# A change to a kernel

A Trainium2 kernel in Tile. Each change is traced through the code before it is run; then its result is given, and at the end why.

## The inputs

From the reference program:

~~~python
D_MODEL = 1024
BATCH = 1
SEQ = 1024
DEPTH = 1
DEC_BATCH = 8
DEC_SEQ = 4
PAST_LEN = 4096
PAGE_SIZE = 128
N_HEADS_A = 8
N_KV_A = 2
HD_A = 64
GROUP_A = N_HEADS_A // N_KV_A
WINDOW = 128
BLOCK = WINDOW
ROPE_THETA = 500000.0
ROPE_DIM = HD_A // 4
N_HEADS_R = 4
DK_R = 128
DV_R = 256
RET_CHUNK = 128
RET_THETA = 10000.0
D_FF = 3 * D_MODEL
CONV_W = 3
EPS = 1e-6
NEG_INF = -1e30
Q_A = N_HEADS_A * HD_A
KV_A = N_KV_A * HD_A
QK_R = N_HEADS_R * DK_R
V_R = N_HEADS_R * DV_R
D_IN = Q_A + 2 * KV_A + 2 * QK_R + 2 * V_R + 2 * D_MODEL
kernel_name = 'hybrid_swa_sink_retention_convffn_step'
_drawn_inputs = setup_inputs
def setup_inputs(seed: int = 0) -> dict:
    key = jax.random.key(seed)
    ks = jax.random.split(key, 20)
    F2 = 2 * D_FF
    def nrm(k, shape, scale):
        return jax.random.normal(k, shape, jnp.float32) * scale
    return {
        'x_prompt': nrm(ks[0], (BATCH, SEQ, D_MODEL), 1.0),
        'x_sample': nrm(ks[1], (DEC_BATCH, DEC_SEQ, D_MODEL), 1.0),
        'cache_k': nrm(ks[2], (DEPTH, DEC_BATCH, WINDOW, N_KV_A, HD_A), 1.0),
        'cache_v': nrm(ks[3], (DEPTH, DEC_BATCH, WINDOW, N_KV_A, HD_A), 1.0),
        'state_ret': nrm(ks[4], (DEPTH, DEC_BATCH, N_HEADS_R, DK_R, DV_R), 0.3),
        'state_conv': nrm(ks[5], (DEPTH, DEC_BATCH, CONV_W - 1, F2), 1.0),
        'w_in': nrm(ks[6], (DEPTH, D_MODEL, D_IN), D_MODEL ** -0.5),
        'attn_sinks': nrm(ks[7], (DEPTH, N_HEADS_A), 0.5),
        'w_a_proj': nrm(ks[8], (DEPTH, Q_A, D_MODEL), Q_A ** -0.5),
        'w_r_proj': nrm(ks[9], (DEPTH, V_R, D_MODEL), V_R ** -0.5),
        'w_o': nrm(ks[10], (DEPTH, D_MODEL, D_MODEL), D_MODEL ** -0.5),
        'g_pre_mix': 1.0 + nrm(ks[11], (DEPTH, D_MODEL), 0.05),
        'g_post_mix': 1.0 + nrm(ks[12], (DEPTH, D_MODEL), 0.05),
        'g_pre_ffn': 1.0 + nrm(ks[13], (DEPTH, D_MODEL), 0.05),
        'g_post_ffn': 1.0 + nrm(ks[14], (DEPTH, D_MODEL), 0.05),
        'w_up': nrm(ks[15], (DEPTH, D_MODEL, F2), D_MODEL ** -0.5),
        'conv_w': nrm(ks[16], (DEPTH, CONV_W, F2), CONV_W ** -0.5),
        'conv_b': nrm(ks[17], (DEPTH, F2), 0.01),
        'w_down': nrm(ks[18], (DEPTH, D_FF, D_MODEL), D_FF ** -0.5),
    }
def setup_inputs(seed=0):
    import zlib
    import numpy as np
    out = dict(_drawn_inputs(seed))
    spreads = {}
    factors = {'attn_sinks': 22.64, 'conv_b': 6.899}
    for name, (base, spread) in spreads.items():
        noise = np.random.default_rng([zlib.crc32(name.encode()), seed]).standard_normal(out[name].shape)
        drawn = base * np.exp(spread * noise) if base else spread * noise
        out[name] = __import__('jax').numpy.asarray(drawn.astype(out[name].dtype))
    for name, factor in factors.items():
        out[name] = (out[name] * factor).astype(out[name].dtype)
    return out
~~~

## The kernel

This version passes the check below. Parts that the changes do not touch are left out, as marked.

~~~python
import itertools
import numpy as np
from contextlib import ExitStack
import concourse.bass as bass
import concourse.tile as tile
from concourse import mybir
from concourse.masks import make_identity
F32 = mybir.dt.float32
F32R = mybir.dt.float32r
U32 = mybir.dt.uint32
AF = mybir.ActivationFunctionType
ALU = mybir.AluOpType
AX = mybir.AxisListType
PSUM = bass.MemoryType.PSUM
DRAM = bass.MemoryType.DRAM
P = 128
D = 1024
KD = D // P
SEQ = 1024
NB = 8
DB, DS = 8, 4
NS = DB * DS
T = NS + SEQ
SMP = 8
CHUNKS = [(0, 288), (288, 384), (672, 384)]
CTILES = [(8, 0, 1), (2, 3, 4), (5, 6, 7)]
LCHUNKS = [(0, 416), (416, 384), (800, 256)]
LTILES = [(8, 0, 1, 2), (3, 4, 5), (6, 7)]
PAST = 4096
DFF = 3072
F2 = 2 * DFF
NPAIR = DFF // P
SLICE = 4
EPS = 1e-6
NEG = -1e30
Q0, K0, V0, QR0, KR0, VR0, GR0, GA0, GM0 = (
    0, 512, 640, 768, 1280, 1792, 2816, 3840, 4864)
GAMMA = [1.0 - 2.0 ** (-5 - h) for h in range(4)]
DK_SCALE = 128.0 ** -0.5
def rows(tt):
    return NS if tt == SMP else P
def cols(tt):
    return slice(0, NS) if tt == SMP else slice(NS + P * tt, NS + P * tt + P)
def constants():
    f = np.float32
    pos = np.concatenate([np.tile(PAST + np.arange(DS), DB), np.arange(SEQ)]).astype(f)
    half = 8
    inv = (f(1) / np.power(500000.0, np.arange(half) / half).astype(f)).astype(f)
    ang = (pos[None, :] * inv[:, None]).astype(f)
    ca, sa = np.cos(ang).astype(f), np.sin(ang).astype(f)
    acos, asin = np.concatenate([ca, ca]), np.concatenate([-sa, sa])
    lin = np.concatenate([np.arange(63, dtype=f) * f(1 / 63), np.ones(1, f)])
    ang = (f(1) / np.power(1e4, lin.astype(np.float64)).astype(f)).astype(f)
    ang = np.repeat(ang, 2)
    th = (pos[None, :] * ang[:, None]).astype(f)
    rcos, rsin = np.cos(th).astype(f), np.sin(th).astype(f)
    rsin[0::2] *= f(-1)
    i = np.arange(P)
    up = np.zeros((P, 2, P), np.uint32)
    up[:, :, :] = (i[None, None, :] > i[:, None, None])
    tri = np.zeros((P, 1, P), f)
    tri[:, 0, :] = i[:, None] <= i[None, :]
    smask = np.full((P, T), NEG, f)
    dmask = np.zeros((P, 4, 2, P), f)
    oeps = np.ones((P, 2, 4), f)
    kdec = np.zeros((P, 2, 4), f)
    bm = np.zeros((P, DB), f)
    for b in range(DB):
        for t in range(DS):
            for g in range(4):
                r = g * NS + b * DS + t
                smask[r, b * P + t + 1:(b + 1) * P] = 0
                smask[r, DB * P + DS * b:DB * P + DS * b + t + 1] = 0
                bm[r, b] = 1
    for h in range(4):
        g = np.float64(GAMMA[h])
        dmask[:, h, 0, :] = np.where(i[:, None] <= i[None, :],
                                     (g ** -(i + 1.0) * DK_SCALE)[:, None], 0)
        oeps[:, 0, h] = EPS * g ** (-2.0 * (i + 1.0))
        kdec[:, 0, h] = g ** (127.0 - i) * DK_SCALE
        t = i % DS
        oeps[:, 1, h] = EPS * g ** (-2.0 * (t + 1.0))
        kdec[:, 1, h] = g ** (3.0 - t) * DK_SCALE
        for r in range(P):
            j = r % NS
            dmask[r, h, 1, j:(j // DS + 1) * DS] = g ** -(j % DS + 1.0) * DK_SCALE
    return dict(acos=acos, asin=asin, rcos=rcos, rsin=rsin, up=up, tri=tri, smask=smask,
                dmask=dmask, oeps=oeps, kdec=kdec, bm=bm)
A_SHUF = [i + 8 if i < 8 else (i - 8 if i < 16 else i) for i in range(32)]
R_SHUF = [i ^ 1 for i in range(32)]
NPRE = 3
N_T = 16
NGA = 2
NGR = 4
NG1 = 1
NLAST = 2
A11, A12, A22, S1, S2, S3, S4 = range(7)
PORD = (A11, A12, S2, S3, A22, S1, S4)
HW = T // 4
ROWS_A22 = [(0, NS), (NS, P), (NS + P, HW - NS - P), (2 * HW + 8, P), (2 * HW + 8 + P, P)]
ROWS_S4 = [(HW, P), (HW + P, P), (2 * HW - 8, 16)]
LASTP = [(0, 136, [(3 * HW, 8), (3 * HW + 8, P)]), (136, 128, [(3 * HW + 136, P)])]
NU = 6 * DB
UW = NU + 2 + SEQ
def trunk(ctx, tc, I, O):
    nc = tc.nc
    mult, add, sub = ALU.mult, ALU.add, ALU.subtract
    V, S, G, TE = nc.vector, nc.scalar, nc.gpsimd, nc.tensor
    ld, st = nc.sync, nc.gpsimd
    def pool(name, bufs=1, stack=None, side="right", **kw):
        if stack is not None:
            kw.update(side=side, reuse_waits="tile")
        return (stack or ctx).enter_context(tc.tile_pool(name=name, bufs=bufs, **kw))
    w_in, w_up, w_down = I["w_in"][0], I["w_up"][0], I["w_down"][0]
    w_o, w_a, w_r = I["w_o"][0], I["w_a_proj"][0], I["w_r_proj"][0]
    xp, xs_in = I["x_prompt"][0], I["x_sample"].rearrange("b t d -> (b t) d")
    dram = pool("dram", space=DRAM)
    gm_d = dram.tile([2 * KD, P, T], F32, name="gm_d")
    a_d = dram.tile([KD, P, T], F32, name="a_d")
    z_d = dram.tile([4, P, 7, 2, HW], F32, name="z_d")
    r_d = dram.tile([4, 1, P, KD, 2 * P], F32, name="r_d")
    new_d = dram.tile([2, NS, P], F32, name="new_d")
    qk_d = dram.tile([4, 2, P, T], F32, name="qk_d")
    gr_d = dram.tile([4, 2, P, T], F32, name="gr_d")
    b12_d = dram.tile([2, P, 4, HW], F32, name="b12_d")
    v_d = dram.tile([4, NB + 1, P, 256], F32, name="v_d")
    x2_d = dram.tile([NB + 1, P, D], F32, name="x2_d")
    h_d = dram.tile([NPAIR, P, T], F32, name="h_d")
    t_d = dram.tile([NPAIR // 2, P, 4, 2, HW], F32, name="t_d")
    s_d = dram.tile([4, 3, P, KD, 2 * P], F32, name="s_d")
    cst = pool("cst")
    sml = pool("sml", 4)
    wraw = pool("wraw", 2)
    wsp = pool("wsp", 3)
    x_stack, t_stack, ps_stack, tr_stack, at_stack = (ExitStack() for _ in range(5))
    xpool = pool("xpool", stack=x_stack, side="left")
    tpool = pool("tpool", N_T, stack=t_stack, side="left")
    def ppool(name, bufs, stack):
        return pool(name, bufs, stack=stack, side="left", space=PSUM)
    def small_pools():
        return [ppool(n, b, ps_stack) for n, b in (("pmm", 2), ("pa", 3), ("pb", 2), ("pc1", 1))]
    pmm, pa, pb, pc1 = small_pools()
    def TT(name, shape=(P, T), dt=F32):
        return tpool.tile(list(shape), dt, name=name, tag="T")
    gt_stack, rt_stack, ph_stack = ExitStack(), ExitStack(), ExitStack()
    gpool = pool("gpool", 2, stack=gt_stack)
    rpool = pool("rpool", 3, stack=rt_stack)
    def RT(name):
        return rpool.tile([P, 384], F32, name=name, tag="rope")
    def GT(name):
        return gpool.tile([P, 384], F32, name=name, tag="stage")
    def pin(ins):
        tc.keep_in_program_order(ins)
    PIN = [False]
    def pinned(ins):
        if PIN[0]:
            pin(ins)
    def psum(pl, tag, dt=F32):
        return pl.tile([P, 512], dt, name="ps_" + tag, tag=tag)
    def ps_mm():
        return psum(pmm, "mm")
    def ps_a(dt=F32):
        return psum(pa, "a", dt)
    def ps_b(dt=F32):
        return psum(pb, "b", dt)
    def ps_c(dt=F32):
        return psum(pc1, "c", dt)
    def ps_8(j=0):
        return psum(p8, "mt"[j])
    def ps_t():
        return ps_8(1)
    ident = cst.tile([P, P], F32, name="ident")
    make_identity(nc, ident)
    mhalf = cst.tile([P, 16], F32, name="mhalf")
    G.memset(mhalf, -0.5)
    X = (xpool.tile([P, KD, T], F32R, name="xh"), xpool.tile([P, KD, T], F32R, name="xl"))
    def f32(ap):
        return ap.bitcast(F32)
    def ew(eng, out, in0, in1, op):
        if eng is V:
            pinned(V.scalar_tensor_tensor(out=out, in0=in0, scalar=1.0, in1=in1, op0=mult, op1=op))
        else:
            eng.tensor_tensor(out=out, in0=in0, in1=in1, op=op)
    def split(hi, lo, src, eng=None):
        pinned(S.copy(out=hi, in_=src))
        ew(eng or V, lo, src, f32(hi), sub)
    def weights(k, n, parts, where=None, eng=None, later=None):
        raw = wraw.tile([P, k, n], F32, name="w_raw", tag="raw")
        for dst, src in parts:
            ld.dma_start(out=dst(raw), in_=src)
        if where is not None:
            tag = {"tag": "T"} if where is tpool else {"bufs": 2}
            hi = where.tile([P, k, n], F32R, name="w_hiT", **tag)
            lo = where.tile([P, k, n], F32R, name="w_loT", **tag)
        else:
            hi = wsp.tile([P, k, n], F32R, name="w_hi", tag="hi")
            lo = wsp.tile([P, k, n], F32R, name="w_lo", tag="lo")
        if later is not None:
            later.append(lambda: pinned(S.copy(out=hi, in_=raw)))
            later.append(lambda: ew(eng or V, lo, raw, f32(hi), sub))
            return hi, lo
        S.copy(out=hi, in_=raw)
        ew(eng or V, lo, raw, f32(hi), sub)
        return hi, lo
    def wcols(w, c0, n, r0=0, k=KD, **kw):
        src = w[r0:r0 + k * P, c0:c0 + n].rearrange("(k p) n -> p k n", p=P)
        return weights(k, n, [(lambda r: r, src)], **kw)
    def mm3(ps, wh, wl, xh, xl, start, stop, **kw):
        TE.matmul(ps, wh, xh, start=start, stop=False, **kw)
        TE.matmul(ps, wh, xl, start=False, stop=False, **kw)
        TE.matmul(ps, wl, xh, start=False, stop=stop, **kw)
    def sample_cols(t):
        for i in range(2):
            G.tensor_copy(out=t[:, :, NS * i:NS * i + NS], in_=X[i][:, :, 0:NS])
    def actX(k, c0, n):
        return X[0][:, k, c0:c0 + n], X[1][:, k, c0:c0 + n]
    def gemm_chunk(w, act, c0, n, nk=KD, n0=0, ps=None):
        wh, wl = w
        ps = ps_mm() if ps is None else ps
        for k in range(nk):
            xh, xl = act(k, c0, n)
            mm3(ps[:, :n], wh[:, k, n0:n0 + P], wl[:, k, n0:n0 + P], xh, xl, k == 0, k == nk - 1)
        return ps[:, :n]
    def gemm(w, act, evac, nk=KD, n0=0):
        for ci, (c0, n) in enumerate(CHUNKS):
            evac(ci, c0, n, gemm_chunk(w, act, c0, n, nk, n0))
    def rsqrt_mean(ss, n, r, c, eps=EPS):
        ms = sml.tile([P, 16], F32, name="ms")
        pinned(V.tensor_scalar(out=ms[:r, :c], in0=ss, scalar1=1.0 / n, scalar2=eps, op0=mult, op1=add))
        rs = sml.tile([P, 16], F32, name="rs")
        G.tensor_tensor(out=rs[:r, :c], in0=ms[:r, :c], in1=mhalf[:r, :c], op=ALU.pow)
        return rs[:r, :c]
    def quad_sums(w, d, m, pt, kk, q):
        q = q[:, :, :2 * P]
        for u in range(2):
            r0, c0 = 1024 * pt + 512 * kk, (m + 4 * u) * P
            pin(ld.dma_start(out=q[:, :, u * P:u * P + P],
                             in_=w[r0:r0 + 512, c0:c0 + P].rearrange("(k p) n -> p k n", p=P)))
        a11, a12, a21, a22 = (q[:, r::2, u * P:u * P + P] for u in range(2) for r in range(2))
        ew(V, a22, a21, a22, add)
        ew(V, a21, a11, a21, sub)
        ew(V, a11, a22, a11, sub)
        ew(V, a12, a12, a11, sub)
        st.dma_start(out=d[m, pt, :, 4 * kk:4 * kk + 4], in_=q)
    def down_sums(n, q):
        quad_sums(w_down, s_d, n // 6, n // 2 % 3, n % 2, q)
    def quad_weights(raw, w, d, p, c, pt):
        for e in range(2):
            m = 2 * c + e
            if p in (A11, A12, A22):
                v = w[1024 * pt:1024 * pt + 1024].rearrange("(k r p) n -> r p k n", r=2, p=P)
                src = v[p != A11, :, :, (m + 4 * (p == A22)) * P:(m + 4 * (p == A22) + 1) * P]
            else:
                r, u = {S2: (0, 0), S4: (1, 0), S3: (0, 1), S1: (1, 1)}[p]
                src = d[m, pt, :, r::2, u * P:u * P + P]
            ld.dma_start(out=raw[:, 4 * e:4 * e + 4], in_=src)
        hi = wsp.tile([P, KD, P], F32R, name="w_hi", tag="hi")
        lo = wsp.tile([P, KD, P], F32R, name="w_lo", tag="lo")
        split(hi, lo, raw)
        return hi, lo
    NSPL = [0]
    wx = {}
    def w_split(src, eng):
        NSPL[0] += 1
        if NSPL[0] % 7 == 0:
            t = wx["sum"].tile([P, 8, P], F32R, name="w7x")
        else:
            t = wsp.tile([P, 8, P], F32R, name="w7", tag=("hi", "lo")[NSPL[0] % 7 % 2])
        S.copy(out=t[:, 0:4], in_=src)
        ew(eng, t[:, 4:8], src, f32(t)[:, 0:4], sub)
        return t
    NRAW = [0]
    def pair_weights(w, c0, c1):
        r = []
        for c in (c0, c1):
            NRAW[0] += 1
            raw = (wx["raw"] if NRAW[0] % 3 == 0 else wraw).tile([P, KD, P], F32, name="w_raw", tag="raw")
            ld.dma_start(out=raw, in_=w[:, c:c + P].rearrange("(k p) n -> p k n", p=P))
            r.append(raw)
        return r[0][:, 0:4], r[0][:, 4:8], r[1][:, 0:4], r[1][:, 4:8]
    def pair_split(ws):
        a11, a12, a21, a22 = ws
        s1, s2 = [wx["sum"].tile([P, 4, P], F32, name="s%d" % q) for q in range(2)]
# ... lines 284 to 294 left out
    def quad(j, r, half, a, b):
        c = (2 * j + half) * HW
        return [f32(x)[:, 4 * r:4 * r + 4, c + a:c + b] for x in X]
    def combos(j, a, b, tiles):
        b11, b12, b21, b22 = (quad(j, r, half, a, b) for r in range(2) for half in range(2))
        t2, t3, t = [x[:, :, a:b] for x in tiles]
        ew(V, t3, b22[0], b12[0], sub)
        ew(V, t, b22[1], b12[1], sub)
        ew(V, t3, t3, t, add)
        ew(V, t2, t3, b11[0], add)
        ew(V, t2, t2, b11[1], add)
        ew(V, t, b21[0], t2, sub)
        ew(V, t, t, b21[1], add)
    def t1(j, out, t2, eng):
        b22 = quad(j, 1, 1, 0, HW)
        ew(eng, out, b22[0], t2, sub)
        ew(eng, out, out, b22[1], add)
    def b12_X(j):
        c = (2 * j + 1) * HW
        return X[0][:, 0:4, c:c + HW], X[1][:, 0:4, c:c + HW]
    def xop(ex, p, j, k):
        if (p, j) in ex:
            return ex[p, j][0][:, k], ex[p, j][1][:, k]
        r, half = {A11: (0, 0), A12: (1, 0), S1: (0, 1), S4: (1, 1)}[p]
        c = (2 * j + half) * HW
        return X[0][:, 4 * r + k, c:c + HW], X[1][:, 4 * r + k, c:c + HW]
    def seven(ws, ex, bank, dst, evict, after=None, prime=False):
        banks = {}
        def product(p, j, t):
            b, first = {A11: (0, True), A12: (0, False), S2: (1, False), S3: (1, False),
                        A22: (1, False), S1: (2, True), S4: (2, False)}[p]
            if (j, b) not in banks:
                banks[j, b] = bank(j, b)[:, :HW]
                if b == 1:
                    if prime:
                        TE.matmul(banks[j, 1], t[:, 0], xop(ex, p, j, 0)[0], start=True, stop=True)
                    S.copy(out=banks[j, 1], in_=banks[j, 0])
            ps = banks[j, b]
            for k in range(4):
                xh, xl = xop(ex, p, j, k)
                mm3(ps, t[:, k], t[:, 4 + k], xh, xl, first and k == 0, k == 3,
                    skip_group_check=not first)
            c12, c22 = dst(0, j, 1), dst(1, j, 1)
            if p == S2:
                S.copy(out=c12, in_=ps)
            elif p == A12:
                evict(0, j, 0, ps)
            elif p == S3:
                S.copy(out=c22, in_=ps)
                V.tensor_tensor(out=c22, in0=banks[j, 2], in1=c22, op=add)
            elif p == A22:
                evict(1, j, 0, ps)
            elif p == S4:
                V.tensor_tensor(out=c12, in0=ps, in1=c12, op=add)
        for p, t in zip((A11, S1, S2, A12, S3, A22, S4), ws):
            for j in range(2):
                product(p, j, t)
            if after is not None:
                after(p)
    def project_v(h, xs8, eng):
        wv = [wcols(w_in, VR0 + 256 * h, 256, 512 * i, 4) for i in range(2)]
        for tt in list(range(NB)) + [SMP]:
            ps = ps_mm()[:, :256]
            c = cols(tt)
# ... lines 359 to 367 left out
            if tt == SMP:
                S.copy(out=t, in_=ps[32:64])
                V.tensor_tensor(out=t, in0=ps[0:32], in1=t, op=add)
            elif eng is V:
                V.tensor_copy(out=t, in_=ps)
            else:
                S.copy(out=t, in_=ps)
            st.dma_start(out=v_d[h, tt, :rows(tt)], in_=t)
    def load_x(dst, tt):
        return ld.dma_start(out=dst, in_=xs_in if tt == SMP else xp[tt * P:(tt + 1) * P, :])
    def to_X(src, tt, psf, qs=None):
        n, c = rows(tt), cols(tt)
        per = min(KD, 512 // n)
        for q in range(KD // per) if qs is None else qs:
            ps = psf()
            for k in range(per):
                TE.transpose(ps[:, k * n:(k + 1) * n],
                             src[:, (per * q + k) * P:(per * q + k + 1) * P], ident[:n, :n])
            v = ps[:, :per * n].rearrange("p (k t) -> p k t", k=per)
            split(X[0][:, per * q:per * q + per, c], X[1][:, per * q:per * q + per, c], v)
    def bcast(vec, name):
        t = TT(name, (P, D))
        ld.dma_start(out=t, in_=vec.partition_broadcast(P))
        return t
    def rope(ps, c0, n, mask, cosT, sinT, out):
        sh = RT("sh")
        V.stream_shuffle(sh[:, :n], ps, mask)
        t1 = RT("t1") if out is None else out
        V.tensor_tensor(out=t1[:, :n], in0=ps, in1=cosT[:, c0:c0 + n], op=mult)
        V.tensor_tensor(out=sh[:, :n], in0=sh[:, :n], in1=sinT[:, c0:c0 + n], op=mult)
        V.tensor_tensor(out=t1[:, :n], in0=t1[:, :n], in1=sh[:, :n], op=add)
        return t1[:, :n]
    def norm_load(tt):
        xt = (TT("xt", (P, D)) if tt in (SMP, 0, 1) else p0.tile([P, D], F32, name="xt", bufs=2))[:rows(tt)]
        pin(load_x(xt, tt))
        return xt
    def norm_square(xt):
        n = xt.shape[0]
        xn = p0.tile([P, D], F32, name="xn", bufs=3)[:n]
        ss = sml.tile([P, 1], F32, name="ss")[:n]
        pinned(S.activation(xn, xt, AF.Square, accum_out=ss))
        return xn, ss
    def norm_scale(xn, xt, r, g, n=slice(0, D)):
        pinned(V.scalar_tensor_tensor(out=xn[:, n], in0=xt[:, n], scalar=r, in1=g, op0=mult, op1=mult))
    def norm_in(tt, xt=None):
        n = rows(tt)
        xt = norm_load(tt) if xt is None else xt
        xn, ss = norm_square(xt)
        norm_scale(xn, xt, rsqrt_mean(ss, D, n, 1), g_pre[:n])
        PIN[0] = False
        to_X(xn, tt, ps_a)
    attp = pool("attp", 1, stack=at_stack)
    p0 = pool("p0", 1, stack=ph_stack)
    g_row = p0.tile([1, D], F32, name="g_row")
    one = p0.tile([1, P], F32, name="one")
# ... lines 423 to 426 left out
    g_pre = p0.tile([P, D], F32, name="g_pre")
# ... lines 428 to 431 left out
    kv8 = attp.tile([P, 2, 2, P], F32, name="kv8")
    kT8 = attp.tile([P, NS], F32, name="kT8")
    qs8 = attp.tile([P, 2, 4, NS], F32, name="qs8")
# ... lines 435 to 469 left out
    def q_weights(j, **kw):
        def src(c0):
            return w_in[:, c0:c0 + 64].rearrange("(k p) n -> p k n", p=P)
        return weights(KD, P, [(lambda r: r[:, :, 0:64], src(64 * j)),
                               (lambda r: r[:, :, 64:128], src(256 + 64 * j))], **kw)
    def ev_q(j):
        def ev(ci, c0, n, ps):
            t = rope(ps, c0, n, A_SHUF, acos, asin, None)
            for v in range(2):
                a, b = halves[v], halves[1 - v]
                q = qS[j][v]
                S.activation(q[a, c0:c0 + n], t[a], AF.Copy, scale=0.125)
                V.scalar_tensor_tensor(out=q[b, c0:c0 + n], in0=t[a], scalar=0.125,
                                       in1=f32(q[a, c0:c0 + n]), op0=mult, op1=sub)
                if ci == 0:
                    S.activation(qs8[a, v, j, :], t[a, 0:NS], AF.Copy, scale=0.125)
        return ev
    def ev_gm(m):
        def ev(ci, c0, n, ps):
            t = GT("gstage")[:, :n]
            S.copy(out=t, in_=ps)
            st.dma_start(out=gm_d[m, :, c0:c0 + n], in_=t)
        return ev
# ... lines 493 to 506 left out
    def gain(hf):
        pin(S.copy(out=g_pre[:, hs[hf]], in_=gps[hf]))
# ... lines 509 to 540 left out
    def AT(name, shape, dt=F32, **kw):
        return ap.tile(list(shape), dt, name=name, **kw)
# ... lines 543 to 565 left out
    def attn_pair(jp, blk):
# ... lines 567 to 581 left out
        negm = sml.tile([P, 4], F32, name="negm")
        V.tensor_reduce(out=negm, in_=comb, axis=AX.X, op=ALU.max, negate=True)
        den = sml.tile([P, 4], F32, name="den")
# ... lines 585 to 597 left out
            for s in range(2):
                V.tensor_tensor(out=pc[:, s], in0=f32(ph[:, s]), in1=tri.broadcast_to([P, 4, P]), op=mult)
        po = ps_c().rearrange("p (v g q) -> p v g q", v=2, g=2)
        tmp = AT("pvt", (P, 2, P))
        for v in range(2):
            ops = [(vS[v][:, blk - 1, :], ph), (dS[v][:, blk - 1, :], pc)] if blk else [(vS[v][:, 0, :], ph)]
            for i, (w, pr) in enumerate(ops):
                for s in range(2):
                    TE.matmul(po[:, v], w, pr[:, s, 2 * v:2 * v + 2, :],
                              start=i == 0 and s == 0, stop=i == len(ops) - 1 and s == 1)
            a, b = halves[v], halves[1 - v]
            S.copy(out=tmp[a], in_=po[b, v])
            V.tensor_tensor(out=tmp[a], in0=po[a, v], in1=tmp[a], op=add)
        for jj in range(2):
            split(qS[2 * jp + jj][0][:, c], qS[2 * jp + jj][1][:, c], tmp[:, jj])
    for j in range(2, 4):
        qS.append([TT("qS%d%d" % (j, v), dt=F32R) for v in range(2)])
    for blk in range(NB):
        attn_pair(0, blk)
    for m in range(NG1):
        gemm(wcols(w_in, GA0 + m * P, P), actX, ev_gm(m))
    for j in (2, 3):
        gemm(q_weights(j), actX, ev_q(j))
    for blk in range(NB):
        attn_pair(1, blk)
    for m in range(NG1, NGA):
        gemm(wcols(w_in, GA0 + m * P, P), actX, ev_gm(m))
    smask, cvt, ckT = TT("smask"), TT("cvt", (P, DB, P)), TT("ckT", (P, DB * P))
    ld.dma_start(out=smask, in_=I["smask"])
    ld.dma_start(out=cvt, in_=I["cache_v"][0].rearrange("b r k d -> r b (k d)"))
    ld.dma_start(out=ckT, in_=I["ckT"])
    o8 = AT("o8", (P, P), tag="o8")
    pT9 = AT("pT9", (P, P), tag="pvt")
    G.memset(pT9, 0.0)
    for v in range(2):
        sc = TT("sc", (P, T + 1))
        lq = qs8[:, v].rearrange("p g t -> p (g t)")
        for c0, n, rhs in ((0, 512, ckT[:, 0:512]), (512, 512, ckT[:, 512:]), (SEQ, NS, kT8)):
            ps = ps_a()
            TE.matmul(ps[:, :n], lq, rhs, start=True, stop=True)
            V.tensor_tensor(out=sc[:, c0:c0 + n], in0=ps[:, :n], in1=smask[:, c0:c0 + n], op=add)
        G.tensor_copy(out=sc[:, T:], in_=sinkc[:, v:v + 1])
        negm = sml.tile([P, 1], F32, name="negm8")
        V.tensor_reduce(out=negm, in_=sc, axis=AX.X, op=ALU.max, negate=True)
        den = sml.tile([P, 4], F32, name="den")[:, :1]
        S.activation(sc, sc, AF.Exp, bias=negm, accum_out=den)
        V.reciprocal(out=den, in_=den)
        V.tensor_scalar(out=sc, in0=sc, scalar1=den, scalar2=None, op0=mult)
        pT = AT("pT", (P, DB, P), tag="pc", bufs=2)
        for q in range(2):
            ps = ps_b()
            for i in range(4):
                TE.transpose(ps[:, i * P:(i + 1) * P], sc[:, (4 * q + i) * P:(4 * q + i + 1) * P], ident)
            S.copy(out=pT[:, 4 * q:4 * q + 4, :], in_=ps.rearrange("p (b q) -> p b q", q=P))
        ps = ps_b()
        TE.transpose(ps[:NS, :P], sc[:, SEQ:T], ident)
        S.copy(out=pT9[:NS, :], in_=ps[:NS, :P])
        a = halves[v]
        po = ps_c()
        for b in range(DB):
            TE.matmul(po[a, :P], cvt[:, b, a], pT[:, b, :], start=b == 0, stop=False)
        TE.matmul(po[a, :P], kv8[:, 1, 1, a], pT9, start=False, stop=True)
        S.copy(out=o8[a], in_=po[a, :P])
    for j in range(4):
        split(qS[j][0][:, 0:NS], qS[j][1][:, 0:NS], o8[:, NS * j:NS * j + NS])
    x8v = AT("x8v", (P, KD, 2 * NS), F32R, tag="ph", bufs=2)
    sample_cols(x8v)
    for h in range(2):
        project_v(h, x8v, V)
    ph_stack.close()
    at_stack.close()
    p2 = pool("p2", 1, stack=ph_stack)
    wx["sum"] = wx["raw"] = p2
    def SG(name):
        return p2.tile([P, T], F32, name=name, tag="stg", bufs=5)
    def quarters(t):
        return t.rearrange("p (k x) -> p k x", k=4)
    rcos, rsin = TT("rcos"), TT("rsin")
    ld.dma_start(out=rcos, in_=I["rcos"])
    ld.dma_start(out=rsin, in_=I["rsin"])
    def actA(k, c0, n):
        return qS[k][0][:, c0:c0 + n], qS[k][1][:, c0:c0 + n]
    def attn_proj(mm):
        def src(r0):
            return w_a[r0:r0 + 256, 256 * mm:256 * mm + 256].rearrange("(g d) n -> d g n", d=64)
        w = weights(4, 256, [(lambda r: r[0:64], src(0)), (lambda r: r[64:128], src(256))])
        for half in range(2):
            m = 2 * mm + half
            gt = SG("gm")
            if m < NGA:
                ld.dma_start(out=gt, in_=gm_d[m])
                S.activation(gt, gt, AF.Sigmoid)
            for c0, n in CHUNKS[1:] + CHUNKS[:1]:
                ps = gemm_chunk(w, actA, c0, n, 4, half * P)
                if m < NGA:
                    V.tensor_tensor(out=gt[:, c0:c0 + n], in0=ps, in1=gt[:, c0:c0 + n], op=mult)
                else:
                    S.copy(out=gt[:, c0:c0 + n], in_=ps)
            st.dma_start(out=(a_d if m < NGA else gm_d)[m], in_=gt)
    ex1 = {}
    def x_sums(j):
        b12 = b12_X(j)
        sv = quarters(SG("sv"))
        ew(V, sv, f32(b12[0]), f32(b12[1]), add)
        st.dma_start(out=b12_d[j], in_=sv)
        t2, t3, t = tiles = [quarters(SG("ts")) for _ in range(3)]
        combos(j, 0, HW, tiles)
        u1 = quarters(SG("ts"))
        t1(j, u1, t2, V)
        split(*b12, u1)
        for p, src in ((S2, t2), (S3, t3), (A22, t)):
            ex1[p, j] = [TT("ex", (P, 4, HW), F32R) for _ in range(2)]
            split(*ex1[p, j], src)
    attn_proj(0)
    attn_proj(1)
    x_sums(0)
    attn_proj(2)
    attn_proj(3)
    x_sums(1)
    ps_stack.close()
    p6 = ppool("p6", 1, ps_stack)
    def in_bank(j, b):
        return psum(p6, "j%db%d" % (j, b))
    def post_qk(h):
        def post(out):
            for i, o in enumerate(out):
                sh = SG("sh")
                V.stream_shuffle(sh, o, R_SHUF)
                ew(V, o, o, rcos, mult)
                ew(V, sh, sh, rsin, mult)
                ew(V, o, o, sh, add)
                st.dma_start(out=qk_d[h, i], in_=o)
        return post
    def post_gate(h):
        def post(out):
            for e, o in enumerate(out):
                S.activation(o, o, AF.Silu)
                st.dma_start(out=gr_d[h, e], in_=o)
        return post
    def post_ga(m0):
        def post(out):
            for m, o in enumerate(out, m0):
                y = SG("ya")
                ld.dma_start(out=y, in_=gm_d[m])
                S.activation(o, o, AF.Sigmoid)
                ew(V, o, o, y, mult)
                st.dma_start(out=a_d[m], in_=o)
        return post
    def post_gm(m0):
        def post(out):
            for m, o in enumerate(out, m0):
                st.dma_start(out=gm_d[KD + m], in_=o)
        return post
    pairs = []
    for h in range(4):
        pairs += [(QR0 + P * h, KR0 + P * h, post_qk(h)),
                  (GR0 + 256 * h, GR0 + 256 * h + P, post_gate(h))]
    pairs += [(GA0 + m * P, GA0 + m * P + P, post_ga(m)) for m in range(NGA, KD, 2)]
    pairs += [(GM0 + m * P, GM0 + m * P + P, post_gm(m)) for m in range(0, NGR, 2)]
    def in_ahead(n):
        ws = pair_split(pair_weights(w_in, *pairs[n][:2]))
        return itertools.chain([next(ws) for _ in range(NPRE)], ws)
    def in_pair(ws, first):
        out = [SG("pair") for _ in range(2)]
        def dst(u, j, half):
            c = (2 * j + half) * HW
            return out[u][:, c:c + HW]
        seven(ws, ex1, in_bank, dst, lambda u, j, half, ps: S.copy(out=dst(u, j, half), in_=ps),
              prime=first)
        return out
    ws = in_ahead(0)
    for n, (_, _, post) in enumerate(pairs):
        out = in_pair(ws, n == 0)
        if n + 1 < len(pairs):
            ws = in_ahead(n + 1)
        post(out)
        if n < 8:
            quad_sums(w_r, r_d, n // 2, 0, n % 2, quarters(SG("q")))
        elif n < 12:
            down_sums(12 + n, quarters(SG("q")))
    for j in range(2):
        sv = quarters(SG("sv"))
        ld.dma_start(out=sv, in_=b12_d[j])
        split(*b12_X(j), sv)
    ps_stack.close()
    pmm, pa, pb, pc1 = small_pools()
    for nm in "kv":
        pin(st.dma_start(out=O[nm + "_sample"][0].rearrange("b r k d -> b r (k d)")[:, 0:P - DS, :],
                         in_=I["cache_" + nm][0].rearrange("b r k d -> b r (k d)")[:, DS:P, :]))
    ph_stack.close()
    rp = pool("rp", 1, stack=ph_stack)
    def ST(name, shape, dt=F32, **kw):
        return rp.tile(list(shape), dt, name=name, **kw)
    oeps = ST("oeps", (P, 2, 4))
    kdec = ST("kdec", (P, 2, 4))
    bm = ST("bm", (P, DB))
    for nm, t in (("oeps", oeps), ("kdec", kdec), ("bm", bm)):
        ld.dma_start(out=t, in_=I[nm])
    xs8 = ST("xs8", (P, KD, 2 * NS), F32R)
    sample_cols(xs8)
    q8 = ST("q8", (P, 2 * NS * (DB + 1)), F32R)
    G.memset(f32(q8), 0.0)
    QD = 2 * NS + DS
    q8d = [q8[:, NS * i:NS * i + QD * DB].rearrange("p (b x) -> p b x", x=QD)[:, :, 0:DS]
           for i in range(2)]
    def rep(a):
        return a.rearrange("p (o t) -> p o t", o=1).broadcast_to([P, 4, NS])
    def halves_of(t):
        return t.rearrange("p (j x c) -> p j x c", j=2, x=2)
    def z_sums(h, z, j):
        (b11, b12), (b21, b22) = ([halves_of(t)[:, j, x] for x in range(2)] for t in z)
        t1, t2, t3, t4 = (q[:, i] for q in (TT("zt", (P, 4, HW)),) for i in range(4))
        ew(V, t1, b12, b11, sub)
        ew(V, t3, b22, b12, sub)
        ew(V, t2, b22, t1, sub)
        ew(V, t4, b21, t2, sub)
        for i, t in enumerate((t1, t2, t3, t4)):
            st.dma_start(out=z_d[h, :, 3 + i, j], in_=t)
    gates = {}
    def ret_head(h):
        gL, gS = float(GAMMA[h] ** 128), float(GAMMA[h] ** 4)
        dm = ST("dm", (P, 2, P), bufs=2)
        ld.dma_start(out=dm, in_=I["dmask"][:, h])
        qr, kr = TT("qr"), TT("kr")
        for i, t in enumerate((qr, kr)):
            ld.dma_start(out=t, in_=qk_d[h, i])
        r8 = ST("r8", (P, 2, P), bufs=2)
        for i, t in enumerate((qr, kr)):
            S.copy(out=r8[:, i, :].rearrange("p (o t) -> p o t", o=4), in_=rep(t[:, 0:NS]))
        gt = gates[h] = [TT("gate%d" % e) for e in range(2)]
        for e in range(2):
            ld.dma_start(out=gt[e], in_=gr_d[h, e])
        def finish(o, tt):
            n, c = rows(tt), cols(tt)
            ssq = sml.tile([P, 1], F32, name="ss")[:n]
            junk = ST("junk_r", (P, 256), mybir.dt.bfloat16)[:n]
            S.activation(junk, o, AF.Square, accum_out=ssq)
            r = rsqrt_mean(ssq, 256, n, 1, oeps[:n, int(tt == SMP), h:h + 1])
            src, o = o, ST("o", (P, 256), tag="o", bufs=3)[:n]
            V.tensor_scalar(out=o, in0=src, scalar1=r, scalar2=None, op0=mult)
            ps = ps_c()
            for e in range(2):
                TE.transpose(ps[:, e * P:e * P + n], o[:, e * P:(e + 1) * P], ident[:n, :n])
            for e in range(2):
                V.tensor_tensor(out=gt[e][:, c], in0=ps[:, e * P:e * P + n], in1=gt[e][:, c], op=mult)
        vs = ST("vs8", (P, 256), tag="o", bufs=3)[:NS]
        ld.dma_start(out=vs, in_=v_d[h, SMP, :NS])
        v8 = ST("v8", (P, 256), F32R, bufs=2)
        S.copy(out=v8[0:32], in_=vs)
        S.copy(out=v8[64:96], in_=vs)
        V.tensor_tensor(out=v8[32:64], in0=vs, in1=f32(v8)[0:32], op=sub)
        V.tensor_tensor(out=v8[96:128], in0=vs, in1=f32(v8)[0:32], op=sub)
        ps = ps_a()
        TE.matmul(ps[:, :P], r8[:, 1, :], r8[:, 0, :], start=True, stop=True)
        TE.transpose(ps[:, P:2 * P], r8[:, 1, :], ident)
        t8 = ST("t8", (P, 2, P), tag="o", bufs=3)
        V.tensor_tensor(out=t8[:, 0], in0=ps[:, :P], in1=dm[:, 1], op=mult)
        S.mul(t8[:, 1], ps[:, P:2 * P], kdec[:, 1, h:h + 1])
        h8 = ST("h8", (P, 2, P), F32R)
        S.copy(out=h8[:, 0:2], in_=t8)
        V.tensor_tensor(out=h8[64:, 0:2], in0=t8[64:], in1=f32(h8)[64:, 0:2], op=sub)
        split(*q8d, r8[:, 0, 0:NS].rearrange("p (b t) -> p b t", t=DS))
        po = ps_b()[:2 * NS, :256]
        TE.matmul(po, h8[:, 0, 0:2 * NS], v8, start=True, stop=False)
        for bb in range(0, DB, 4):
            s0 = TT("s0", (P, 4, 256))
            ld.dma_start(out=s0, in_=I["state_ret"][0, bb:bb + 4, h].rearrange("b k e -> k b e"))
            s0s = [TT("s0s", (P, 4, 256), F32R) for _ in range(2)]
            split(*s0s, s0)
            for b in range(4):
                q = q8[:, 2 * NS * (bb + b):2 * NS * (bb + b + 1)]
                for s in range(2):
                    TE.matmul(po, q, s0s[s][:, b], start=False, stop=bb + b == DB - 1 and s == 1)
            for b2 in range(0, 4, 2):
                pk = ps_a()
                for b in range(2):
                    kb = ST("kb", (P, P), F32R, bufs=2)
                    V.tensor_scalar(out=kb, in0=f32(h8)[:, 1], scalar1=bm[:, bb + b2 + b:bb + b2 + b + 1],
                                    scalar2=None, op0=mult)
                    TE.matmul(pk[:, 256 * b:256 * b + 256], kb, v8, start=True, stop=True)
                sb = s0[:, b2:b2 + 2]
                V.scalar_tensor_tensor(out=sb, in0=sb, scalar=gS,
                                       in1=pk.rearrange("p (b e) -> p b e", b=2), op0=mult, op1=add)
            st.dma_start(out=O["ret_sample"][0, bb:bb + 4, h].rearrange("b k e -> k b e"), in_=s0)
        os8 = ST("os8", (P, 256), tag="o", bufs=3)[:NS]
        S.copy(out=os8, in_=po[NS:2 * NS])
        V.tensor_tensor(out=os8, in0=po[0:NS], in1=os8, op=add)
        finish(os8, SMP)
        yield
        state = sts = None
        for tt in range(NB):
            c = cols(tt)
            vt = TT("vt", (P, 4, 256), F32R)
            raw, vh, vl = f32(vt)[:, 2], vt[:, 0], vt[:, 1]
            ld.dma_start(out=raw, in_=v_d[h, tt])
            split(vh, vl, raw)
            ps = ps_a()
            TE.matmul(ps[:, :P], kr[:, c], qr[:, c], start=True, stop=True)
            TE.transpose(ps[:, P:2 * P], kr[:, c], ident)
            s32 = ST("s32", (P, P), bufs=2)
            V.tensor_tensor(out=s32, in0=ps[:, :P], in1=dm[:, 0], op=mult)
            sT = ST("sT", (P, 2, P), F32R, bufs=2)
            split(sT[:, 0], sT[:, 1], s32)
            kt = ST("kt", (P, 2, P), F32R, bufs=2)
            S.mul(kt[:, 0], ps[:, P:2 * P], kdec[:, 0, h:h + 1])
            V.scalar_tensor_tensor(out=kt[:, 1], in0=ps[:, P:2 * P], scalar=kdec[:, 0, h:h + 1],
                                   in1=f32(kt)[:, 0], op0=mult, op1=sub)
            po = ps_b()[:, :256]
            mm3(po, sT[:, 0], sT[:, 1], vh, vl, True, tt == 0)
            if tt:
                qs = ST("qs", (P, 2, P), F32R, bufs=2)
                split(qs[:, 0], qs[:, 1], qr[:, c])
                mm3(po, qs[:, 0], qs[:, 1], sts[:, 0], sts[:, 1], False, True)
            pk = ps_a()[:, :256]
            mm3(pk, kt[:, 0], kt[:, 1], vh, vl, True, True)
            ns_ = ST("state", (P, 256), bufs=4)
            if tt:
                V.scalar_tensor_tensor(out=ns_, in0=state, scalar=gL, in1=pk, op0=mult, op1=add)
            else:
                V.tensor_copy(out=ns_, in_=pk)
            state = ns_
            if tt < NB - 1:
                sts = ST("sts", (P, 2, 256), F32R, bufs=2)
                split(sts[:, 0], sts[:, 1], state)
            else:
                st.dma_start(out=O["ret_prompt"][0, 0, h], in_=state)
            finish(po, tt)
            if tt in (4, NB - 1):
                z_sums(h, gt, tt // 5)
            yield
        he, ho = (halves_of(t) for t in gt)
        if h < 3:
            st.dma_start(out=z_d[h, :, 0], in_=he[:, :, 0])
            st.dma_start(out=z_d[h, :, 1], in_=ho[:, :, 0])
        st.dma_start(out=z_d[h, :, 2], in_=ho[:, :, 1])
    for h in (0, 2):
        both = [ret_head(h), ret_head(h + 1)]
        for _ in range(NB + 2):
            for g in both:
                next(g, None)
        if h == 0:
            for v in (2, 3):
                project_v(v, xs8, S)
    ZP = [(r, j, half) for j in range(2) for half in range(2) for r in range(2)]
    ZN = [0, 1, 2, 3, 4, 5, 6, 7, 0, 1, 2, 3, 6, 7]
    def z_place(n):
        r, j, half = ZP[ZN[n]]
        c = (2 * j + half) * HW
        return [x[:, 4 * r:4 * r + 4, c:c + HW] for x in X]
    def load_z(n, raw):
        if n >= 2 * len(PORD):
            return
        p, j = PORD[n // 2], n % 2
        op = {A11: 0, A12: 1, S4: 2, S1: 3, S2: 4, S3: 5, A22: 6}[p]
        nk = 3 if p in (A11, A12) else 4
        ins = st.dma_start(out=raw[:, :nk], in_=z_d[:nk, :, op, j].rearrange("k p c -> p k c"))
        if n < 4:
            pin(ins)
        split(*(x[:, :nk] for x in z_place(n)), raw[:, :nk])
        if nk == 3:
            split(*(x[:, 3] for x in z_place(n)), halves_of(gates[3][op])[:, j, 0])
    for m in range(NGR, KD - NLAST):
        gemm(wcols(w_in, GM0 + m * P, P), actX, ev_gm(KD + m))
    wlast = [wcols(w_in, GM0 + m * P, P) for m in range(KD - NLAST, KD)]
# ... lines 962 to 975 left out
    def load_zt(n):
        load_z(n, tr.tile([P, 4, HW], F32, name="t%d" % (n % 3)))
    for n in range(4, 8):
        load_zt(n)
    def merge(m, half):
        ga = [gpool.tile([P, 2, HW], F32, name=q) for q in ("g_in", "a_in")]
        for t, d in zip(ga, (gm_d[KD + m], a_d[m])):
            ld.dma_start(out=t, in_=halves_of(d)[:, :, half])
        S.activation(ga[0], ga[0], AF.Sigmoid)
        v = halves_of(Gr[m])[:, :, half]
        V.tensor_tensor(out=v, in0=v, in1=ga[0], op=mult)
        V.tensor_tensor(out=v, in0=v, in1=ga[1], op=add)
    def z_done(p, m, j, ps):
        c11, c12, c21, c22 = (halves_of(Gr[m + 4 * u])[:, j, x] for u in range(2) for x in range(2))
        if p == A11:
            S.copy(out=c22, in_=ps)
        elif p == A12:
            S.copy(out=c11, in_=ps)
        elif p == S2:
            V.tensor_tensor(out=c12, in0=ps, in1=c22, op=add)
        elif p in (S3, S1):
            V.tensor_tensor(out=c22, in0=ps, in1=c22, op=add)
        elif p == A22:
            V.tensor_tensor(out=c21, in0=ps, in1=c22, op=add)
        else:
# ... lines 1001 to 1004 left out
    def merged_to_X(half):
        for j in range(2):
            c = (2 * j + half) * HW
            for k in range(KD):
                split(X[0][:, k, c:c + HW], X[1][:, k, c:c + HW], Gr[k][:, c:c + HW])
    def z_weights(n):
        return quad_weights(wraw.tile([P, KD, P], F32, name="w_raw", tag="raw"), w_r, r_d, PORD[n // 2],
                            n % 2, 0)
    wo, zb = [], {}
    wnext = z_weights(0)
    for pi, p in enumerate(PORD):
        first = p not in (A12, S3, S4)
        for c in range(2):
            hi, lo = wnext
            if 2 * pi + c + 1 < 2 * len(PORD):
                wnext = z_weights(2 * pi + c + 1)
            for e in range(2):
# ... lines 1022 to 1043 left out
    raws = {j: [tr.tile([P, 4, HW], F32, name="t%d" % q) for q in range(3)] for j in range(1)}
    for tt in [0, 4, SMP, 1, 2, 3, 5, 6, 7]:
# ... lines 1046 to 1051 left out
        s2 = sml.tile([P, 2], F32, name="s2")[:r_]
# ... lines 1053 to 1077 left out
        s1 = sml.tile([P, 1], F32, name="ss")[:r_]
# ... lines 1079 to 1091 left out
    u3p.tile([P, 208], F32, name="below_u", bufs=1)
    fup = pool("fup", 2, stack=f_stack, side="left")
    ex = {(p, j): [e[:, i] for e in (epool.tile([P, 2, 4, HW], F32R, name="ex%d%d" % (p, j), tag="ex"),) for i in range(2)]
          for p, j in ((S2, 0), (S3, 0), (A22, 0), (S2, 1), (S3, 1), (A22, 1))}
    wx["sum"], wx["raw"] = wsum, u3p
    def extra(j, a, b):
        t2, t3, t = [x[:, :, a:b] for x in raws[j]]
        for p, src in ((S2, t2), (S3, t3), (A22, t)):
            split(ex[p, j][0][:, :, a:b], ex[p, j][1][:, :, a:b], src)
    fconst = fcp.tile([P, 1056], F32, name="fconst")
# ... lines 1102 to 1106 left out
    def smp(a):
        return a.rearrange("p (b t) -> p b t", t=DS)
    def u_dst(u, g, j, half):
        a = (2 * j + half) * HW
        return u[:, g, NU + 2 + max(a - NS, 0):NU + 2 + a + HW - NS]
    def u_tile(i):
        u = fup.tile([P, 2, UW], F32, name="u_ext")
        us = u[:, :, :NU].rearrange("p g (b x) -> p g b x", x=6)
        G.memset(u[:, :, NU:NU + 2], 0.0)
        for g in range(2):
            G.tensor_copy(out=us[:, g, :, 0:2], in_=csn[:, g, i, :].rearrange("p (b w) -> p b w", w=2))
        return u, us
    def evict(u, us, g, j, half, ps):
        if j == half == 0:
            S.copy(out=us[:, g, :, 2:6], in_=smp(ps[:, :NS]))
            ps = ps[:, NS:]
        S.copy(out=u_dst(u, g, j, half), in_=ps)
    ahead = {}
    def prepare(i):
        ws = pair_split(pair_weights(w_up, i * P, (NPAIR + i) * P))
        u, us = u_tile(i)
        ahead[i] = itertools.chain([next(ws) for _ in range(NPRE)], ws), u, us
    def pair(i):
        ws, u, us = ahead.pop(i)
        def after(p):
            for n in LOADS.get(p, ()):
                load_h(n)
        seven(ws, ex, lambda j, b: ps_8(j), lambda g, j, half: u_dst(u, g, j, half),
              lambda g, j, half, ps: evict(u, us, g, j, half, ps), after if i == NPAIR - 1 else None)
        return u, us
    XS = []
# ... lines 1138 to 1142 left out
    NH = 6 * len(PORD)
    def load_h(n):
# ... lines 1145 to 1154 left out
        raw = tr.tile([P, 4, HW], F32, name="t%d" % (n % 3))[:, :nk]
# ... lines 1156 to 1160 left out
    def conv(i, u, us):
# ... lines 1162 to 1165 left out
        for g in range(2):
            c = fp.tile([P, T], F32, name="c_out", bufs=3)
# ... lines 1168 to 1185 left out
        st.dma_start(out=h_d[i], in_=cs[1])
        g = hprev.pop()
        t23, t41 = (tr.tile([P, 4, HW], F32, name="t%d" % q) for q in range(2))
        ew(V, t41[:, 2:], g[:, :, 1], g[:, :, 0], sub)
# ... lines 1190 to 1195 left out
    def eight(i):
        u, us = u_tile(i)
        for g in range(2):
            w = wcols(w_up, (g * NPAIR + i) * P, P)
            for j in range(2):
                for half in range(2):
                    ps = gemm_chunk(w, actX, (2 * j + half) * HW, HW, ps=ps_8(j))
                    evict(u, us, g, j, half, ps)
        return u, us
    plain = [eight(0)]
    extra(0, 0, HW)
    raws[1] = [tr.tile([P, 4, HW], F32, name="t%d" % q) for q in range(3)]
    tmp = fp.tile([P, T], F32, name="c_out", bufs=3).rearrange("p (k x) -> p k x", k=4)
# ... lines 1209 to 1216 left out
    LOADS = {A11: (0, 1), S1: (2, 3), A12: (4, 5), S4: (6, 7)}
# ... lines 1218 to 1220 left out
    for i in range(len(plain), NPAIR):
# ... lines 1222 to 1227 left out
        if i < NPAIR - 2:
            down_sums(i - 2, tr.tile([P, 4, HW], F32, name="t2"))
        done = u
    def down_weights(p, c, pt):
        raw = (wraw if p == A11 and c == 0 else fd).tile([P, KD, P], F32, name="w_raw", tag="raw", bufs=2 if p == A11 and c == 0 else 4)
        return quad_weights(raw, w_down, s_d, p, c, pt)
# ... lines 1234 to 1242 left out
    acc = {m: fd.tile([P, T], F32, name="acc%d" % m) for m in (4, 5, 6, 7, 0, 1, 2, 3)}
    def load_x2(r0, n):
        x2 = fd.tile([P, D], F32, name="x2", bufs=3)[:n]
        src = x2_d[SMP, :NS] if r0 == 0 else x2_d.rearrange("t p d -> (t p) d")[r0 - NS:r0 - NS + n]
        ld.dma_start(out=x2, in_=src)
        return x2
    def final(r0, n, x2, end=False):
        dst = ys if r0 == 0 else O["y_prompt"][0, r0 - NS:r0 - NS + n]
        y = fp.tile([P, D], F32, name="y", tag="c_out", bufs=3)[:n]
        s2 = sml.tile([P, 2], F32, name="s2")[:n]
# ... lines 1253 to 1272 left out
    def norm(n, end=False):
        for _ in range(n):
            i = rdone[0]
            rdone[0] += 1
            final(*rws[i], x2s[i], end)
            if i + 3 < len(rws):
                x2s.append(load_x2(*rws[i + 3]))
    def C(m, u, j, half):
        c = (2 * j + half) * HW
        return acc[m + 4 * u][:, c:c + HW]
    def finish(p, m, j, ps):
        c12, c22 = C(m, 0, j, 1), C(m, 1, j, 1)
        if p == A11:
            S.copy(out=c22, in_=ps)
        elif p == A12:
            S.copy(out=C(m, 0, j, 0), in_=ps)
        elif p == S2:
            V.tensor_tensor(out=c12, in0=ps, in1=c22, op=add)
        elif p in (S3, S1):
            V.tensor_tensor(out=c22, in0=ps, in1=c22, op=add)
        elif p == A22:
            V.tensor_tensor(out=C(m, 1, j, 0), in0=ps, in1=c22, op=add)
        if p in (S1, S4):
# ... lines 1296 to 1313 left out
    for pi, p in enumerate(PORD[:-1]):
        if p == A22:
            g_pf = fd.tile([P, D], F32, name="g_pf")
            ld.dma_start(out=g_pf, in_=I["g_post_ffn"][0].partition_broadcast(P))
            x2s += [load_x2(*r) for r in rws[:3]]
        for c in range(2):
            for pt in range(3):
                products(p, c, pt, range(2), w=wfirst.pop(0) if wfirst else None)
                for j in range(2 if c else 0):
                    load_h(6 * pi + 2 * pt + j + 8)
            if p == S1:
                norm(2)
    for j in range(2):
        for c in range(2):
# ... lines 1328 to 1331 left out
            if j == c == 0:
                norm(1)
            elif j == 0:
                norm(1)
            else:
                norm(2)
    ws = [products(S4, 1, pt, (1,), (0,)) for pt in range(3)]
    for a, n, r in LASTP:
# ... lines 1340 to 1342 left out
        V.tensor_tensor(out=c12, in0=banks[1, 1, 1], in1=c12, op=add)
        norm(len(r), end=True)
    fr_stack.close()
    tr_stack.close()
# ... lines 1347 to 1349 left out
_INS = ["x_prompt", "x_sample", "cache_k", "cache_v", "state_ret", "state_conv", "w_in",
        "attn_sinks", "w_a_proj", "w_r_proj", "w_o", "g_pre_mix", "g_post_mix", "g_pre_ffn",
        "g_post_ffn", "w_up", "conv_w", "conv_b", "w_down"]
_OUTS = [("y_prompt", (1, 1024, 1024)), ("y_sample", (8, 4, 1024)),
# ... lines 1354 to 1357 left out
def build(arrays):
    import concourse.bacc as bacc
    nc = bacc.Bacc("TRN2", target_bir_lowering=False, num_devices=1)
    ins = {k: nc.dram_tensor("in_" + k, a.shape, mybir.dt.from_np(a.dtype),
                             kind="ExternalInput").ap() for k, a in arrays.items()}
    outs = {k: nc.dram_tensor("out_" + k, s, F32, kind="ExternalOutput").ap() for k, s in _OUTS}
    with tile.TileContext(nc, schedule_with_timeline_sim=True) as tc:
        with ExitStack() as ctx:
            trunk(ctx, tc, ins, outs)
    return nc
def lay_in(inputs):
    a = {k: np.ascontiguousarray(inputs[k]) for k in _INS}
    w = np.concatenate([a.pop("conv_w")[0], a.pop("conv_b")])
    a["cwT"] = np.ascontiguousarray(w.reshape(4, 2, NPAIR, P).transpose(3, 1, 0, 2).reshape(P, 192))
    c = a.pop("state_conv")[0].reshape(2 * DB, 2, NPAIR, P)
    a["ctxT"] = np.ascontiguousarray(c.transpose(3, 1, 2, 0).reshape(P, 768))
    a["ckT"] = np.ascontiguousarray(a["cache_k"][0].transpose(2, 3, 0, 1).reshape(P, DB * P))
    a.update(constants())
    return a
def lay_out(got):
    got["conv_prompt"] = got["conv_pT"].reshape(P, 2, F2 // P).transpose(1, 2, 0).reshape(1, 1, 2, F2)
    got["conv_sample"] = (got["conv_sT"].reshape(P, F2 // P, 2 * DB).transpose(2, 1, 0)
                          .reshape(1, DB, 2, F2))
    return tuple(np.ascontiguousarray(got[k]) for k in
                 ("y_prompt", "y_sample", "k_prompt", "v_prompt", "ret_prompt", "conv_prompt",
                  "k_sample", "v_sample", "ret_sample", "conv_sample"))
def kernel(**inputs):
    from concourse.bass_utils import run_bass_kernel_spmd
    arrays = lay_in(inputs)
    nc = build(arrays)
    r = run_bass_kernel_spmd(nc, [{"in_" + k: a for k, a in arrays.items()}], core_ids=[0])
    return lay_out({k: r.results[0]["out_" + k] for k, _ in _OUTS})
~~~

## The check

Each version is built for the chip and then run in the instruction-level simulator with its race detector on. The run must end, and the outputs must be finite and agree with the reference within bounds. A version can fail by a data race, a semaphore race, a deadlock, NaN or inf, wrong values, a read of memory that it has not written, or a refusal by the build. The simulator fills memory that was never written with NaN and refuses most reads of bytes that still belong to an earlier tile. Tile gives a tile its slot at its first write; tiles of one tag take their slots in the order in which the code first writes them, while other ready work may be reordered; a deadlock over slots is found when the kernel is built.

## Change 1, to the kernel above

~~~diff
--- before.py
+++ after.py
@@ -90,9 +90,9 @@
 R_SHUF = [i ^ 1 for i in range(32)]
 NPRE = 3
 N_T = 16
-NGA = 2
-NGR = 4
-NG1 = 1
+NGA = 8
+NGR = 0
+NG1 = 3
 NLAST = 2
 A11, A12, A22, S1, S2, S3, S4 = range(7)
 PORD = (A11, A12, S2, S3, A22, S1, S4)
~~~

### Trace

1. The single hunk alters three constants.
 - NGA 2 to 8: sets which m take the sigmoid in `attn_proj`, the extent of the second plain gate loop, and the `post_ga` entries of `pairs`. Touches `gm_d`, `a_d`, the "stage" tag and `len(pairs)`.
 - NGR 4 to 0: sets the `post_gm` entries of `pairs` and the late loop `range(NGR, KD - NLAST)`. Touches `gm_d[8..13]`.
 - NG1 1 to 3: splits the plain gate gemms around the second attention pass.

2. Gate columns GA. `for m in range(NG1)` now runs m = 0, 1, 2 and `range(NG1, NGA)` runs 3..7, each with `gemm(wcols(w_in, GA0 + m * P, P), actX, ev_gm(m))`. The last slice starts at 3840 + 896 = 4736 and ends at 4864 = GM0, in bounds. Chunks (0,288), (288,384), (672,384) cover 1056 columns, so `gm_d[0..7]` is fully written. The stage tile is [P, 384], enough for n = 384.

3. Reads of those rows. `attn_proj(mm)` for mm = 0..3 gives m = 0..7, all below 8. Each does `ld.dma_start(out=gt, in_=gm_d[m])`, a sigmoid, the product, and a store by `(a_d if m < NGA else gm_d)[m]`. Does `a_d` stay complete without `post_ga`? Yes: m = 0..7 all land in `a_d` here, and `merge` reads `a_d[m]`. The sigmoid sits on ScalarE over SBUF and the product takes one PSUM input and one SBUF input, both legal.

4. Gate columns GM. The `post_gm` entries vanish. The late loop runs m = 0..5 and writes `gm_d[KD + m]`, rows 8..13; `wlast` holds the weights of m = 6, 7. Is X valid then? `x_sums` overwrote the B12 quarters, but after the pair loop `split(*b12_X(j), sv)` restores them from `b12_d[j]`, written inside `x_sums`. The `load_z` calls printed with arguments come after `wlast`. Offsets end at 4864 + 768 = 5632. This place holds.

5. The list itself. The four heads append 2 entries each, 8 in all. `range(8, 8, 2)` and `range(0, 0, 2)` add nothing. Before the change the length was 8 + 3 + 2 = 13. Now n runs 0..7. First trip n = 0: `prime=True`, then `in_ahead(1)`. Middle trip n = 4: queries of head 2. Last trip n = 7: `n + 1 < len(pairs)` is false, so no weights are fetched ahead. The generator chain ends cleanly.

6. Side work in that loop. `if n < 8: quad_sums(w_r, r_d, n // 2, 0, n % 2, ...)` covers m = 0..3 and kk = 0, 1, so `r_d` is complete. `elif n < 12: down_sums(12 + n, ...)` needed n = 8..11. Those trips no longer exist, so `down_sums(20)` to `down_sums(23)` are not called here.

7. Does another call make them? The other printed call is `if i < NPAIR - 2: down_sums(i - 2, ...)`. With NPAIR = 24 the largest i is 21, giving index 19. The two sites tiled 0..19 and 20..23; the second part is gone. Lines 1218 to 1227 are partly left out, and no unseen call is assumed.

8. Which bytes are missing? `down_sums(n, q)` addresses `s_d[n // 6, n // 2 % 3]` with kk = n % 2. Indices 20 and 21 give m = 3, pt = 1, kk = 0 and 1. Indices 22 and 23 give m = 3, pt = 2. So `s_d[3, 1]` and `s_d[3, 2]`, 128 x 8 x 256 floats each, have no writer.

9. Are they read? The down loop calls `products(p, c, pt, range(2), ...)` for c = 0, 1 and pt = 0..2; the body of `products` is left out, but `down_weights(p, c, pt)` is printed and ends in `quad_weights(raw, w_down, s_d, p, c, pt)`. There m = 2c + e reaches 3 at c = 1, e = 1. For p = S2 the source is `d[m, pt, :, r::2, u * P:u * P + P]`, thus `s_d[3, 1, :, 0::2, 0:128]`. A11 and A12 come from `w_down` directly, so S2 with c = 1, pt = 1 meets the hole first. `split(hi, lo, raw)` would then carry the fill value into the weights.

10. Remaining place: counters. `NRAW` after the pairs is 16 rather than 26, so the phase of `NRAW[0] % 3 == 0` shifts in the up projection. It still alternates two `wraw` tiles with one from `wx["raw"]`. `NSPL` advances by seven per pair if `pair_split` makes seven splits; its body is partly left out. No printed line turns either shift into a stall.

11. Weighing. The gate moves in steps 2 to 4 are consistent. The certain fault, on every schedule, is the DMA in `quad_weights` reading `s_d[3, 1]` and then `s_d[3, 2]`, DRAM that nothing writes. Unwritten memory holds NaN, so if the read itself were tolerated, NaN would reach the down projection outputs. The forecast is a failure by a read of never-written memory, with NaN as the closest alternative label.

Verdict before the run: it reads memory that it has not written, or goes out of bounds (chance of passing: 4 in 100).

### Result

The version produced NaN or inf.

~~~text
NonfiniteError: s_d_69 has 65536 nan elements, 100%
~~~

## Trying a fix

Steps 6 to 9 found it: indices 20 to 23 of `down_sums` are lost, leaving `s_d[3, 1]` and `s_d[3, 2]` unwritten. The 65536 NaN elements, 100%, are one source slice of `quad_weights`, 128 x 4 x 128. The repair must call all four indices within eight trips.

~~~diff
--- before.py
+++ after.py
@@ -774,6 +774,6 @@
         if n < 8:
             quad_sums(w_r, r_d, n // 2, 0, n % 2, quarters(SG("q")))
-        elif n < 12:
-            down_sums(12 + n, quarters(SG("q")))
+        if n >= len(pairs) - 4:
+            down_sums(24 + n - len(pairs), quarters(SG("q")))
     for j in range(2):
         sv = quarters(SG("sv"))
~~~

With `len(pairs)` at 8, trips 4 to 7 call `down_sums(20)` to `down_sums(23)`, so both holes in `s_d` are filled before the down projection. Each of those trips now takes two "q" tiles from the five "stg" slots; each is released by its own store, so no cycle of waits appears. Left-out lines and the shifted schedule could still hide a fault, but the failing version built and ran as far as this read, so a pass is likely. Chance of passing: 90 in 100.

The patched version passed the check.

The pass confirms that the four restored calls supply what the down projection reads; the patched version was not run on a chip. The patch cures the fault and gives up no part of the change, though trips 4 to 7 each carry two sums. "The repair must call all four indices within eight trips" is too strong: calls after the loop, before `ph_stack.close()`, would also come before the reads. No run tested that placement.

## Why change 1 failed

The rule that decides the case is that every scratch byte needs a writer before its read. It follows from the code; the NaN fill is the simulator's. Before the change the 13 entries of `pairs` carried the loop through n = 8 to 11, the trips that made these sums. A chip would be harmed: it would multiply by whatever that DRAM held (not run).

The trace in hindsight. The cause was found, but the outcome was named inexactly: step 11 forecast "a failure by a read of never-written memory", while the check let the read be reported as NaN contents, the alternative that step also named. Steps 6 to 9 decided it.

Step 10 is false in "either shift": under its own assumption of seven splits per pair, `NSPL` is 56 against 91, both multiples of 7, so only the `NRAW` phase shifts.

Steps 7, 9 and 10 rested partly on left-out lines. The failing result supports that no unseen call fills the missing block, and the patched version's pass shows that the remaining `NRAW` shift does no harm in the check. The failing result does not settle whether `s_d[3, 2]` was wholly empty.

To carry over. When a constant changes the length of a list whose loop also carries side work keyed to the trip number, count the trips again and check that every side-work index, and so every scratch block read later, is still produced.
